# A change to a kernel

A Trainium2 kernel in Tile for eight cores. Each change is traced through the code before it is run; then its result is given, and at the end why.

## The inputs

From the reference program:

~~~python
D_MODEL = 4096
BATCH = 1
SEQ = 256
DEPTH = 1
MIX_WIDTH = D_MODEL
CONV_WIDTH = MIX_WIDTH // 2
ATTN_WIDTH = MIX_WIDTH - CONV_WIDTH
HEAD_DIM = 128
N_Q_HEADS = ATTN_WIDTH // HEAD_DIM
N_KV_HEADS = max(1, N_Q_HEADS // 4)
GQA_GROUP = N_Q_HEADS // N_KV_HEADS
KV_WIDTH = N_KV_HEADS * HEAD_DIM
WINDOW = 128
BLOCK = 128
DN_ALPHA = (2.0 * DEPTH) ** 0.25
DN_BETA = (8.0 * DEPTH) ** -0.25
LN_EPS = 1e-5
NEG_INF = -1e30
OFF_CB = 0
OFF_CC = OFF_CB + CONV_WIDTH
OFF_CH = OFF_CC + CONV_WIDTH
OFF_CZ = OFF_CH + CONV_WIDTH
OFF_Q = OFF_CZ + CONV_WIDTH
OFF_K = OFF_Q + ATTN_WIDTH
OFF_V = OFF_K + KV_WIDTH
OFF_AZ = OFF_V + KV_WIDTH
PROJ_WIDTH = OFF_AZ + ATTN_WIDTH
kernel_name = "hybrid_shortconv_swa_deepnorm_encoder"
_drawn_inputs = setup_float32
def setup_float32(seed: int = 0) -> dict:
    key = jax.random.key(0)
    ks = jax.random.split(key, 10)
    x = jax.random.normal(ks[0], (BATCH, SEQ, D_MODEL), jnp.float32)
    emb_ln_g = 1.0 + 0.02 * jax.random.normal(ks[1], (D_MODEL,), jnp.float32)
    emb_ln_b = 0.02 * jax.random.normal(ks[2], (D_MODEL,), jnp.float32)
    col_scale = (jnp.ones((PROJ_WIDTH,), jnp.float32)
                 .at[OFF_CH:OFF_CZ].set(DN_BETA)
                 .at[OFF_V:OFF_AZ].set(DN_BETA))
    w_in = (jax.random.normal(ks[3], (DEPTH, D_MODEL, PROJ_WIDTH), jnp.float32)
            * (D_MODEL ** -0.5) * col_scale)
    conv_w = jax.random.normal(ks[4], (DEPTH, 3, CONV_WIDTH), jnp.float32) * (3.0 ** -0.5)
    sink = 0.5 * jax.random.normal(ks[5], (DEPTH, N_Q_HEADS), jnp.float32)
    w_out = (jax.random.normal(ks[6], (DEPTH, MIX_WIDTH, D_MODEL), jnp.float32)
             * (MIX_WIDTH ** -0.5) * DN_BETA)
    ln_g = 1.0 + 0.02 * jax.random.normal(ks[7], (DEPTH, D_MODEL), jnp.float32)
    ln_b = 0.02 * jax.random.normal(ks[8], (DEPTH, D_MODEL), jnp.float32)
    return {"x": x, "emb_ln_g": emb_ln_g, "emb_ln_b": emb_ln_b, "w_in": w_in,
            "conv_w": conv_w, "sink": sink, "w_out": w_out, "ln_g": ln_g, "ln_b": ln_b}
def setup_float32(seed=0):
    import zlib
    import numpy as np
    out = dict(_drawn_inputs(seed))
    spreads = {}
    factors = {'emb_ln_g': 2.707, 'emb_ln_b': 2.752, 'sink': 64.0, 'ln_g': 7.968, 'ln_b': 7.991}
    for name, (base, spread) in spreads.items():
        noise = np.random.default_rng([zlib.crc32(name.encode()), seed]).standard_normal(out[name].shape)
        drawn = base * np.exp(spread * noise) if base else spread * noise
        out[name] = __import__('jax').numpy.asarray(drawn.astype(out[name].dtype))
    for name, factor in factors.items():
        out[name] = (out[name] * factor).astype(out[name].dtype)
    return out
def setup_inputs():
    return {k: jnp.asarray(v).astype(jnp.bfloat16) for k, v in setup_float32(0).items()}
~~~

## The kernel

This version passes the check below.

~~~python
import numpy as np
import concourse.bass as bass
import concourse.tile as tile
from concourse import masks, mybir
FP32 = mybir.dt.float32
BF16 = mybir.dt.bfloat16
ALU = mybir.AluOpType
ACTF = mybir.ActivationFunctionType
AX = mybir.AxisListType
D = 4096
S = 256
NCORES = 8
CW = 2048
KB = 16
OFF_CB, OFF_CC, OFF_CH, OFF_CZ = 0, 2048, 4096, 6144
OFF_Q, OFF_K, OFF_AZ = 8192, 10240, 11264
EPS = 1e-5
ALPHA = 2.0 ** 0.25
SCALE = 128 ** -0.5
GROUPS = [list(range(8))]
def input_shard_spec():
    return {}
def kernel(tc, ins, outs):
    nc = tc.nc
    x, w_in, w_out = ins["x"], ins["w_in"], ins["w_out"]
    out = outs[0]
    slopes = np.exp2(-8.0 * np.arange(1, 17, dtype=np.float32) / 16).astype(np.float32)
    pp = np.arange(128)[:, None, None]
    mm = np.arange(2)[None, :, None]
    kk = np.arange(256)[None, None, :]
    dist = np.abs(mm * 128 + pp - kk).astype(np.float32)
    negd = np.where(dist <= 128, -dist, -1e32).astype(np.float32)
    slope_t = nc.inline_tensor(slopes.reshape(8, 2), name="slopes_t")
    negd_t = nc.inline_tensor(negd.reshape(128, 512), name="negd_t")
    pid = nc.partition_id()
    with tc.sbuf_pool(name="big", bufs=1) as big, tc.sbuf_pool(
        name="wk", bufs=2
    ) as wk, tc.psum_pool(name="acc", bufs=6) as accp, tc.psum_pool(
        name="tp", bufs=2
    ) as tpp:
        xin = big.tile([128, 2, D], BF16, name="xin", tag="xin")
        wa = big.tile([128, KB, 2, 640], BF16, name="wa", tag="wab")
        wc = big.tile([128, KB, 2, 1024], BF16, name="wc")
        gbrow = big.tile([32, 256], BF16, name="gbrow")
        xv = x[0].rearrange("(m p) c -> p m c", p=128)
        qcol = pid * 256
        kvcol = (pid % 2) * 512 + (pid // 2) * 128
        wv = w_in[0].rearrange("(kb p e) c -> p kb e c", p=128, e=2)
        def load_x(c):
            nc.sync.dma_start(
                out=xin[:, :, c * 512 : (c + 1) * 512], in_=xv[:, :, c * 512 : (c + 1) * 512]
            )
        def load_w(eng, dst, c0, off, n, k0, k1):
            for e in range(2):
                eng.dma_start(
                    out=dst[:, k0:k1, e, c0 : c0 + n], in_=wv[:, k0:k1, e, bass.ds(off, n)]
                )
        def load_wa(k0, k1):
            load_w(nc.sync, wa, 0, OFF_Q + qcol, 256, k0, k1)
            load_w(nc.gpsimd, wa, 256, OFF_K + kvcol, 128, k0, k1)
            load_w(nc.sync, wa, 384, OFF_AZ + qcol, 256, k0, k1)
        load_x(0)
        nc.scalar.dma_start(out=gbrow[0:16, :], in_=ins["emb_ln_g"].rearrange("(k c) -> k c", k=16))
        nc.scalar.dma_start(out=gbrow[16:32, :], in_=ins["emb_ln_b"].rearrange("(k c) -> k c", k=16))
        load_wa(0, 2)
        load_x(1)
        load_wa(2, 4)
        for c in (2, 4, 6):
            load_x(c)
            load_x(c + 1)
            load_wa(2 * c, 2 * c + 4)
        for i, off in enumerate((OFF_CC, OFF_CH, OFF_CB, OFF_CZ)):
            for k0 in range(0, KB, 4):
                load_w(nc.sync, wc, i * 256, off + qcol, 256, k0, k0 + 4)
        identf = big.tile([128, 128], FP32, name="identf")
        masks.make_identity(nc, identf[:])
        identb = big.tile([128, 128], BF16, name="identb")
        nc.vector.tensor_copy(identb[:], identf[:])
        onesf = big.tile([128, 128], FP32, name="onesf")
        nc.vector.memset(onesf[:], 1.0)
        mhalf = big.tile([128, 2], FP32, name="mhalf")
        nc.vector.memset(mhalf[:], -0.5)
        negd_sb = big.tile([128, 512], FP32, name="negd_sb")
        nc.gpsimd.dma_start(out=negd_sb[:], in_=negd_t[:, :])
        slope_sb = big.tile([128, 2], FP32, name="slope_sb")
        nc.gpsimd.dma_start(out=slope_sb[:], in_=slope_t[bass.ds(pid, 1), :].broadcast_to([128, 2]))
        sink_sb = big.tile([128, 2], BF16, name="sink_sb")
        nc.gpsimd.dma_start(
            out=sink_sb[:], in_=ins["sink"][:, bass.ds(pid * 2, 2)].broadcast_to([128, 2])
        )
        sinkf = big.tile([128, 2], FP32, name="sinkf")
        nc.vector.tensor_copy(sinkf[:], sink_sb[:])
        cwb = big.tile([128, 2, 3], BF16, name="cwb")
        for j in range(2):
            nc.gpsimd.dma_start(
                out=cwb[:, j, :],
                in_=ins["conv_w"][0][:, bass.ds(pid * 256 + j * 128, 128)].rearrange("t p -> p t"),
                allow_slow_non_contiguous=True,
            )
        cwf = big.tile([128, 2, 3], FP32, name="cwf")
        nc.vector.tensor_copy(cwf[:], cwb[:])
        bc = {}
        for nm in ("emb_ln_g", "emb_ln_b"):
            t = big.tile([128, 512], BF16, name="bc_" + nm)
            nc.gpsimd.dma_start(
                out=t[:],
                in_=ins[nm].rearrange("(o c) -> o c", o=1)[:, bass.ds(pid * 512, 512)].broadcast_to([128, 512]),
            )
            bc[nm] = t
        for nm in ("ln_g", "ln_b"):
            t = big.tile([128, 512], BF16, name="bc_" + nm)
            nc.gpsimd.dma_start(
                out=t[:], in_=ins[nm][:, bass.ds(pid * 512, 512)].broadcast_to([128, 512])
            )
            bc[nm] = t
        xown = big.tile([128, 2, 512], BF16, name="xown")
        nc.gpsimd.dma_start(out=xown[:], in_=xv[:, :, bass.ds(pid * 512, 512)])
        bias_sb = big.tile([128, 2, 512], FP32, name="bias_sb")
        for j in range(2):
            nc.gpsimd.tensor_scalar(
                bias_sb[:, j, :], negd_sb[:], slope_sb[:, j : j + 1], None, op0=ALU.mult
            )
        hT = big.tile([128, KB, 2, 258], BF16, name="hT", tag="hT")
        gT = big.tile([128, KB, 2], FP32, name="gT")
        ps = tpp.tile([128, 512], FP32, name="tp")
        nc.tensor.transpose(ps[:, 0:32], gbrow[:].bitcast(FP32), identf[0:32, 0:32])
        gbT = ps[:, 0:32].bitcast(BF16).rearrange("p (w k e) -> p w k e", w=2, e=2)
        nc.vector.tensor_copy(gT[:], gbT[:, 0])
        nc.vector.tensor_copy(hT[:, :, :, 256], gbT[:, 0])
        nc.vector.tensor_copy(hT[:, :, :, 257], gbT[:, 1])
        cen = big.tile([128, 2], FP32, name="cen")
        stats = big.tile([128, 2, 8, 6], FP32, name="stats")
        csum = wk.tile([128, 2], FP32, name="csum")
        nc.vector.tensor_reduce(csum[:], xin[:, :, 0:128], axis=AX.X, op=ALU.add)
        nc.vector.tensor_scalar(cen[:], csum[:], 1.0 / 128, None, op0=ALU.mult)
        xc = xin
        acc = [accp.tile([128, 512], FP32, name="acc") for _ in range(5)]
        def center(c):
            for m in range(2):
                nc.vector.tensor_scalar(
                    xc[:, m, c * 512 : (c + 1) * 512],
                    xin[:, m, c * 512 : (c + 1) * 512],
                    cen[:, m : m + 1],
                    None,
                    op0=ALU.subtract,
                )
        def transp(kb):
            ps = tpp.tile([128, 512], FP32, name="tp")
            for m in range(2):
                nc.tensor.transpose(
                    ps[:, m * 128 : (m + 1) * 128],
                    xc[:, m, kb * 256 : (kb + 1) * 256].bitcast(FP32),
                    identf[:],
                )
            pv = ps[:, 0:256].bitcast(BF16).rearrange("p (t e) -> p t e", e=2)
            for e in range(2):
                nc.scalar.activation(
                    hT[:, kb, e, 0:256], pv[:, :, e], ACTF.Copy, scale=gT[:, kb, e : e + 1]
                )
        def mm1(kb):
            for e in range(2):
                for i in range(5):
                    nc.tensor.matmul(
                        acc[i][:, 0:258],
                        wa[:, kb, e, i * 128 : (i + 1) * 128],
                        hT[:, kb, e, :],
                        start=(kb == 0 and e == 0),
                        stop=(kb == KB - 1 and e == 1),
                    )
        for c in range(8):
            center(c)
            for kb in (2 * c, 2 * c + 1):
                transp(kb)
                if kb >= 1:
                    mm1(kb - 1)
            for m in range(2):
                nc.vector.bn_stats(stats[:, m, c, :], xc[:, m, c * 512 : (c + 1) * 512])
        mm1(KB - 1)
        mv = big.tile([128, 2, 2], FP32, name="mv")
        for m in range(2):
            nc.vector.bn_aggr(mv[:, m, :], stats[:, m])
        rstd = big.tile([128, 2], FP32, name="rstd")
        veps = wk.tile([128, 2], FP32, name="veps")
        nc.vector.tensor_scalar(veps[:], mv[:, :, 1], EPS, None, op0=ALU.add)
        nc.gpsimd.tensor_tensor(rstd[:], veps[:], mhalf[:], op=ALU.pow)
        diag = big.tile([128, 2, 2, 128], FP32, name="diag")
        for m in range(2):
            nc.vector.tensor_scalar(
                diag[:, 0, m, :], identf[:], mv[:, m, 0:1], -1.0, op0=ALU.mult, op1=ALU.mult
            )
            nc.vector.tensor_scalar(diag[:, 1, m, :], identf[:], rstd[:, m : m + 1], None, op0=ALU.mult)
        ps = tpp.tile([128, 512], FP32, name="tp")
        nc.tensor.matmul(
            ps[:], onesf[:], diag[:].rearrange("p a m t -> p (a m t)"), start=True, stop=True
        )
        sb = big.tile([128, 2, 256], FP32, name="sb")
        nc.scalar.activation(sb[:].rearrange("p a t -> p (a t)"), ps[:], ACTF.Copy)
        def evac(ps, tag):
            gb = wk.tile([128, 2], FP32, name="gb", bufs=4)
            nc.scalar.activation(gb[:], ps[:, 256:258], ACTF.Copy)
            u = wk.tile([128, 256], FP32, name="u", bufs=2)
            nc.vector.scalar_tensor_tensor(
                u[:], sb[:, 0, :], gb[:, 0:1], ps[:, 0:256], op0=ALU.mult, op1=ALU.add
            )
            r = wk.tile([128, 256], FP32, name="r", bufs=3)
            nc.vector.tensor_tensor(r[:], u[:], sb[:, 1, :], op=ALU.mult)
            return r, gb[:, 1:2]
        qT = big.tile([128, 2, 256], BF16, name="qT")
        kvT = big.tile([128, 256], BF16, name="kvT")
        r, b = evac(acc[2], "kv")
        nc.vector.tensor_scalar(kvT[:], r[:], b, None, op0=ALU.add)
        kv_all = big.tile([128, 8, 256], BF16, name="kv_all")
        with tc.collective(replica_groups=GROUPS, shared_outs=[kv_all[:]], sems=1) as cc:
            inc = cc.remote_dma_broadcast_einops(
                kv_all[:], kvT[:], remote_sem=cc.sems[0], repeat="R p f -> S p R f"
            )
            cc.wait_inc(cc.sems[0], inc, acquire=[kv_all[:]])
        for j in range(2):
            r, b = evac(acc[j], "q")
            nc.vector.tensor_scalar(qT[:, j, :], r[:], b, None, op0=ALU.add)
        def silu_gate(r, b, dst):
            th = wk.tile([128, 256], FP32, name="th", bufs=1)
            z = wk.tile([128, 256], FP32, name="zz", bufs=1)
            nc.vector.tensor_scalar(z[:], r[:], b, None, op0=ALU.add)
            nc.scalar.activation(th[:], z[:], ACTF.Tanh, scale=0.5)
            nc.vector.scalar_tensor_tensor(dst, th[:], 1.0, z[:], op0=ALU.add, op1=ALU.mult)
        gaz = big.tile([128, 2, 256], FP32, name="gaz")
        for j in range(2):
            r, b = evac(acc[3 + j], "az")
            silu_gate(r, b, gaz[:, j, :])
        wo = big.tile([128, 32, 512], BF16, name="wo", tag="wab")
        wov = w_out[0].rearrange("(kt p) c -> p kt c", p=128)
        for k0 in (16, 20, 24, 28, 0, 4, 8, 12):
            nc.sync.dma_start(
                out=wo[:, k0 : k0 + 4, :], in_=wov[:, k0 : k0 + 4, bass.ds(pid * 512, 512)]
            )
        def conv_mm(i, j):
            a = accp.tile([128, 512], FP32, name="acc")
            for kb in range(KB):
                for e in range(2):
                    nc.tensor.matmul(
                        a[:, 0:258],
                        wc[:, kb, e, i * 256 + j * 128 : i * 256 + (j + 1) * 128],
                        hT[:, kb, e, :],
                        start=(kb == 0 and e == 0),
                        stop=(kb == KB - 1 and e == 1),
                    )
            return a
        cvc = [None, None]
        hh = [None, None]
        for j in range(2):
            r, b = evac(conv_mm(0, j), "cc")
            t = wk.tile([128, 256], FP32, name="cc_sb")
            nc.vector.tensor_scalar(t[:], r[:], b, None, op0=ALU.add)
            cvc[j] = t
        kT = big.tile([128, 256], BF16, name="kT")
        vT = big.tile([128, 256], BF16, name="vT")
        nc.vector.tensor_copy(kT[:], kv_all[:, bass.ds((pid // 2) * 2, 1), :].rearrange("p o f -> p (o f)"))
        nc.vector.tensor_copy(vT[:], kv_all[:, bass.ds((pid // 2) * 2 + 1, 1), :].rearrange("p o f -> p (o f)"))
        vtok = big.tile([128, 2, 128], BF16, name="vtok")
        ps = tpp.tile([128, 512], FP32, name="tp")
        psb = ps[:].bitcast(BF16)
        for kblk in range(2):
            nc.tensor.transpose(
                psb[:, kblk * 128 : (kblk + 1) * 128], vT[:, kblk * 128 : (kblk + 1) * 128], identb[:]
            )
        nc.scalar.activation(vtok[:].rearrange("p a d -> p (a d)"), psb[:, 0:256], ACTF.Copy)
        s_sb = bias_sb[:].rearrange("p j (m k) -> p j m k", m=2)
        for j in range(2):
            ps = tpp.tile([128, 512], FP32, name="tp")
            for m in range(2):
                nc.tensor.matmul(
                    ps[:, m * 256 : (m + 1) * 256],
                    qT[:, j, m * 128 : (m + 1) * 128],
                    kT[:],
                    start=True,
                    stop=True,
                )
            nc.vector.scalar_tensor_tensor(
                bias_sb[:, j, :], ps[:], SCALE, bias_sb[:, j, :], op0=ALU.mult, op1=ALU.add
            )
        mx = big.tile([128, 2, 2], FP32, name="mx")
        nc.vector.tensor_reduce(
            mx[:].rearrange("p j m -> p (j m)"), s_sb.rearrange("p j m k -> p (j m) k"), axis=AX.X, op=ALU.max
        )
        nm = big.tile([128, 2, 2], FP32, name="nm")
        esum = big.tile([128, 2, 2], FP32, name="esum")
        esink = big.tile([128, 2, 2], FP32, name="esink")
        pbf = big.tile([128, 2, 2, 256], BF16, name="pbf")
        for j in range(2):
            nc.vector.tensor_scalar(
                nm[:, j, :], mx[:, j, :], sinkf[:, j : j + 1], -1.0, op0=ALU.max, op1=ALU.mult
            )
        for j in range(2):
            nc.scalar.activation(esink[:, j, :], nm[:, j, :], ACTF.Exp, bias=sinkf[:, j : j + 1])
            for m in range(2):
                nc.scalar.activation(
                    pbf[:, j, m, :],
                    s_sb[:, j, m, :],
                    ACTF.Exp,
                    bias=nm[:, j, m : m + 1],
                    accum_out=esum[:, j, m : m + 1],
                )
        den = big.tile([128, 2, 2], FP32, name="den")
        nc.vector.tensor_tensor(den[:], esum[:], esink[:], op=ALU.add)
        rden = big.tile([128, 2, 2], FP32, name="rden")
        nc.vector.reciprocal(rden[:], den[:])
        for j in range(2):
            for m in range(2):
                nc.vector.tensor_scalar(
                    pbf[:, j, m, :], pbf[:, j, m, :], rden[:, j, m : m + 1], 0.5, op0=ALU.mult, op1=ALU.mult
                )
        for j in range(2):
            r, b = evac(conv_mm(1, j), "ch")
            uu = wk.tile([128, 258], FP32, name="uu", bufs=1)
            nc.gpsimd.memset(uu[:], 0.0)
            nc.vector.scalar_tensor_tensor(uu[:, 1:257], r[:], b, cvc[j][:], op0=ALU.add, op1=ALU.mult)
            cv = wk.tile([128, 256], FP32, name="cv")
            nc.vector.tensor_scalar(
                cv[:], uu[:, 0:256], cwf[:, j, 0:1], None, op0=ALU.mult
            )
            nc.vector.scalar_tensor_tensor(cv[:], uu[:, 1:257], cwf[:, j, 1:2], cv[:], op0=ALU.mult, op1=ALU.add)
            nc.vector.scalar_tensor_tensor(cv[:], uu[:, 2:258], cwf[:, j, 2:3], cv[:], op0=ALU.mult, op1=ALU.add)
            cvc[j] = cv
        pT = big.tile([128, 2, 2, 256], BF16, name="pT")
        for j in range(2):
            ps = tpp.tile([128, 512], FP32, name="tp")
            psb = ps[:].bitcast(BF16)
            for kblk in range(2):
                for m in range(2):
                    nc.tensor.transpose(
                        psb[:, kblk * 256 + m * 128 : kblk * 256 + (m + 1) * 128],
                        pbf[:, j, m, kblk * 128 : (kblk + 1) * 128],
                        identb[:],
                    )
            nc.scalar.activation(pT[:, j].rearrange("p a q -> p (a q)"), psb[:, 0:512], ACTF.Copy)
        yA = big.tile([128, 2, 256], BF16, name="yA")
        ps = tpp.tile([128, 512], FP32, name="tp")
        for j in range(2):
            for kblk in range(2):
                nc.tensor.matmul(
                    ps[:, j * 256 : (j + 1) * 256],
                    vtok[:, kblk, :],
                    pT[:, j, kblk, :],
                    start=(kblk == 0),
                    stop=(kblk == 1),
                )
        nc.vector.tensor_tensor(
            yA[:].rearrange("p j q -> p (j q)"), ps[:], gaz[:].rearrange("p j q -> p (j q)"), op=ALU.mult
        )
        y_all = big.tile([128, 4, 8, 256], BF16, name="y_all", tag="xin")
        def gather_y(k, n, src):
            dst = y_all[:, k : k + n]
            with tc.collective(replica_groups=GROUPS, shared_outs=[dst], sems=n) as cc:
                for a in range(n):
                    inc = cc.remote_dma_broadcast_einops(
                        y_all[:, k + a], src[a], remote_sem=cc.sems[a], repeat="R p f -> S p R f"
                    )
                for a in range(n):
                    cc.wait_inc(cc.sems[a], inc, acquire=[y_all[:, k + a]])
        gather_y(0, 2, [yA[:, 0, :], yA[:, 1, :]])
        for j in range(2):
            r, b = evac(conv_mm(2, j), "cb")
            h = wk.tile([128, 256], FP32, name="hcb")
            nc.vector.scalar_tensor_tensor(h[:], r[:], b, cvc[j][:], op0=ALU.add, op1=ALU.mult)
            hh[j] = h
        for j in range(2):
            r, b = evac(conv_mm(3, j), "cz")
            gz = wk.tile([128, 256], FP32, name="gz", bufs=1)
            silu_gate(r, b, gz[:])
            yC = wk.tile([128, 256], BF16, name="yC")
            nc.vector.scalar_tensor_tensor(yC[:], gz[:], 0.5, hh[j][:], op0=ALU.mult, op1=ALU.mult)
            gather_y(2 + j, 1, [yC[:]])
        hres = big.tile([128, 2, 512], FP32, name="hres")
        mean = big.tile([128, 2], FP32, name="mean")
        nc.gpsimd.tensor_tensor(mean[:], mv[:, :, 0], cen[:], op=ALU.add)
        rsa = big.tile([128, 2], FP32, name="rsa")
        nc.gpsimd.tensor_scalar(rsa[:], rstd[:], ALPHA, None, op0=ALU.mult)
        ab = big.tile([128, 512], FP32, name="ab")
        nc.gpsimd.tensor_scalar(ab[:], bc["emb_ln_b"][:], ALPHA, None, op0=ALU.mult)
        for m in range(2):
            nc.gpsimd.tensor_scalar(
                hres[:, m, :], xown[:, m, :], mean[:, m : m + 1], rsa[:, m : m + 1], op0=ALU.subtract, op1=ALU.mult
            )
            nc.gpsimd.tensor_tensor(hres[:, m, :], hres[:, m, :], bc["emb_ln_g"][:], op=ALU.mult)
            nc.gpsimd.tensor_tensor(hres[:, m, :], hres[:, m, :], ab[:], op=ALU.add)
        zp = [accp.tile([128, 512], FP32, name="acc") for _ in range(2)]
        def mm3(m, k, start, stop):
            for r_ in range(8):
                nc.tensor.matmul(
                    zp[m][:],
                    y_all[:, k, r_, m * 128 : (m + 1) * 128],
                    wo[:, (16, 17, 0, 1)[k] + 2 * r_, :],
                    start=start and r_ == 0,
                    stop=stop and r_ == 7,
                )
        for m in range(2):
            mm3(m, 0, True, False)
            mm3(m, 1, False, False)
        for m in range(2):
            mm3(m, 2, False, False)
        o_all = big.tile([128, 2, 8, 512], BF16, name="o_all", tag="hT")
        for m in range(2):
            mm3(m, 3, False, True)
            z = big.tile([128, 512], FP32, name=f"z{m}")
            nc.vector.tensor_tensor(z[:], zp[m][:], hres[:, m, :], op=ALU.add)
            st = big.tile([128, 6], FP32, name=f"st{m}")
            nc.vector.bn_stats(st[:], z[:])
            st_all = big.tile([128, 8, 6], FP32, name=f"st_all{m}")
            with tc.collective(replica_groups=GROUPS, shared_outs=[st_all[:]], sems=1) as cc:
                inc = cc.remote_dma_broadcast_einops(
                    st_all[:], st[:], remote_sem=cc.sems[0], repeat="R p f -> S p R f"
                )
                cc.wait_inc(cc.sems[0], inc, acquire=[st_all[:]])
            mvz = big.tile([128, 2], FP32, name=f"mvz{m}")
            nc.vector.bn_aggr(mvz[:], st_all[:].rearrange("p r f -> p (r f)"))
            vz = big.tile([128, 1], FP32, name=f"vz{m}")
            nc.vector.tensor_scalar(vz[:], mvz[:, 1:2], EPS, None, op0=ALU.add)
            rz = big.tile([128, 1], FP32, name=f"rz{m}")
            nc.gpsimd.tensor_tensor(rz[:], vz[:], mhalf[:, 0:1], op=ALU.pow)
            t = big.tile([128, 512], FP32, name=f"t{m}", tag="t")
            nc.vector.scalar_tensor_tensor(
                t[:], z[:], mvz[:, 0:1], bc["ln_g"][:], op0=ALU.subtract, op1=ALU.mult
            )
            o = big.tile([128, 512], BF16, name=f"o{m}")
            nc.vector.scalar_tensor_tensor(o[:], t[:], rz[:], bc["ln_b"][:], op0=ALU.mult, op1=ALU.add)
            with tc.collective(replica_groups=GROUPS, shared_outs=[o_all[:, m]], sems=1) as cc:
                inc = cc.remote_dma_broadcast_einops(
                    o_all[:, m], o[:], remote_sem=cc.sems[0], repeat="R p f -> S p R f"
                )
                cc.wait_inc(cc.sems[0], inc, acquire=[o_all[:, m]])
            nc.sync.dma_start(
                out=out[0, m * 128 : (m + 1) * 128, :], in_=o_all[:, m].rearrange("p r f -> p (r f)")
            )
~~~

## The check

Each version is built for the chip and then run in the instruction-level simulator with its race detector on. The run must end, and the outputs must be finite and agree with the reference within bounds. A version can fail by a data race, a semaphore race, a deadlock, NaN or inf, wrong values, a read of memory that it has not written, or a refusal by the build. The simulator fills memory that was never written with NaN and refuses most reads of bytes that still belong to an earlier tile. Tile gives a tile its slot at its first write; tiles of one tag take their slots in the order in which the code first writes them, while other ready work may be reordered; a deadlock over slots is found when the kernel is built.

## Change 1, to the kernel above

~~~diff
--- before.py
+++ after.py
@@ -8,18 +8,22 @@
 ACTF = mybir.ActivationFunctionType
 AX = mybir.AxisListType
 D = 4096
-S = 256
-NCORES = 8
-CW = 2048
-KB = 16
+KT = 32
 OFF_CB, OFF_CC, OFF_CH, OFF_CZ = 0, 2048, 4096, 6144
 OFF_Q, OFF_K, OFF_AZ = 8192, 10240, 11264
 EPS = 1e-5
 ALPHA = 2.0 ** 0.25
 SCALE = 128 ** -0.5
 GROUPS = [list(range(8))]
+ALL = ("core_a", "core_b", "hbm")
 def input_shard_spec():
-    return {}
+    return {
+        "sink": (None, ALL),
+        "conv_w": (None, None, ALL),
+        "ln_g": (None, ALL),
+        "ln_b": (None, ALL),
+        "w_out": (None, None, ALL),
+    }
 def kernel(tc, ins, outs):
     nc = tc.nc
     x, w_in, w_out = ins["x"], ins["w_in"], ins["w_out"]
@@ -32,73 +36,63 @@
     negd = np.where(dist <= 128, -dist, -1e32).astype(np.float32)
     slope_t = nc.inline_tensor(slopes.reshape(8, 2), name="slopes_t")
     negd_t = nc.inline_tensor(negd.reshape(128, 512), name="negd_t")
-    pid = nc.partition_id()
     with tc.sbuf_pool(name="big", bufs=1) as big, tc.sbuf_pool(
         name="wk", bufs=2
     ) as wk, tc.psum_pool(name="acc", bufs=6) as accp, tc.psum_pool(
         name="tp", bufs=2
     ) as tpp:
-        xin = big.tile([128, 2, D], BF16, name="xin", tag="xin")
-        wa = big.tile([128, KB, 2, 640], BF16, name="wa", tag="wab")
-        wc = big.tile([128, KB, 2, 1024], BF16, name="wc")
-        gbrow = big.tile([32, 256], BF16, name="gbrow")
+        xin = big.tile([128, 8, 2, 512], BF16, name="xin", tag="xin")
         xv = x[0].rearrange("(m p) c -> p m c", p=128)
+        def load_x(eng, c, a=0, b=512):
+            eng.dma_start(out=xin[:, c, :, a:b], in_=xv[:, :, c * 512 + a : c * 512 + b])
+        gbrow = big.tile([64, 128], BF16, name="gbrow")
+        load_x(nc.scalar, 0)
+        nc.scalar.dma_start(out=gbrow[0:32, :], in_=ins["emb_ln_g"].rearrange("(k c) -> k c", k=32))
+        nc.scalar.dma_start(out=gbrow[32:64, :], in_=ins["emb_ln_b"].rearrange("(k c) -> k c", k=32))
+        warm = big.tile([128, 512], BF16, name="warm")
+        nc.vector.memset(warm[:], 0.0)
+        ident = big.tile([128, 128], BF16, name="ident")
+        masks.make_identity(nc, ident[:])
+        pid = nc.partition_id()
         qcol = pid * 256
         kvcol = (pid % 2) * 512 + (pid // 2) * 128
-        wv = w_in[0].rearrange("(kb p e) c -> p kb e c", p=128, e=2)
-        def load_x(c):
-            nc.sync.dma_start(
-                out=xin[:, :, c * 512 : (c + 1) * 512], in_=xv[:, :, c * 512 : (c + 1) * 512]
-            )
-        def load_w(eng, dst, c0, off, n, k0, k1):
-            for e in range(2):
-                eng.dma_start(
-                    out=dst[:, k0:k1, e, c0 : c0 + n], in_=wv[:, k0:k1, e, bass.ds(off, n)]
-                )
-        def load_wa(k0, k1):
-            load_w(nc.sync, wa, 0, OFF_Q + qcol, 256, k0, k1)
-            load_w(nc.gpsimd, wa, 256, OFF_K + kvcol, 128, k0, k1)
-            load_w(nc.sync, wa, 384, OFF_AZ + qcol, 256, k0, k1)
-        load_x(0)
-        nc.scalar.dma_start(out=gbrow[0:16, :], in_=ins["emb_ln_g"].rearrange("(k c) -> k c", k=16))
-        nc.scalar.dma_start(out=gbrow[16:32, :], in_=ins["emb_ln_b"].rearrange("(k c) -> k c", k=16))
-        load_wa(0, 2)
-        load_x(1)
-        load_wa(2, 4)
-        for c in (2, 4, 6):
-            load_x(c)
-            load_x(c + 1)
-            load_wa(2 * c, 2 * c + 4)
+        wv = w_in[0].rearrange("(kt p) c -> p kt c", p=128)
+        def load_w(dst, off, n, k0, k1):
+            nc.sync.dma_start(out=dst[:, k0:k1, :], in_=wv[:, k0:k1, bass.ds(off, n)])
+        wq = big.tile([128, KT, 256], BF16, name="wq", tag="wq")
+        wkv = big.tile([128, KT, 128], BF16, name="wkv")
+        waz = big.tile([128, KT, 256], BF16, name="waz", tag="waz")
+        wconv = [big.tile([128, KT, 256], BF16, name=f"wc{i}") for i in range(4)]
+        for c in range(8):
+            if c:
+                load_x(nc.sync, c)
+            load_w(wq, OFF_Q + qcol, 256, 4 * c, 4 * c + 4)
+            load_w(waz, OFF_AZ + qcol, 256, 4 * c, 4 * c + 4)
+            load_w(wkv, OFF_K + kvcol, 128, 4 * c, 4 * c + 4)
         for i, off in enumerate((OFF_CC, OFF_CH, OFF_CB, OFF_CZ)):
-            for k0 in range(0, KB, 4):
-                load_w(nc.sync, wc, i * 256, off + qcol, 256, k0, k0 + 4)
-        identf = big.tile([128, 128], FP32, name="identf")
-        masks.make_identity(nc, identf[:])
-        identb = big.tile([128, 128], BF16, name="identb")
-        nc.vector.tensor_copy(identb[:], identf[:])
-        onesf = big.tile([128, 128], FP32, name="onesf")
-        nc.vector.memset(onesf[:], 1.0)
+            for k0 in range(0, KT, 8):
+                load_w(wconv[i], off + qcol, 256, k0, k0 + 8)
         mhalf = big.tile([128, 2], FP32, name="mhalf")
         nc.vector.memset(mhalf[:], -0.5)
-        negd_sb = big.tile([128, 512], FP32, name="negd_sb")
+        epst = big.tile([128, 1], FP32, name="epst")
+        nc.vector.memset(epst[:], EPS)
+        negd_sb = big.tile([128, 512], FP32, name="negd_sb", tag="negd")
         nc.gpsimd.dma_start(out=negd_sb[:], in_=negd_t[:, :])
         slope_sb = big.tile([128, 2], FP32, name="slope_sb")
         nc.gpsimd.dma_start(out=slope_sb[:], in_=slope_t[bass.ds(pid, 1), :].broadcast_to([128, 2]))
         sink_sb = big.tile([128, 2], BF16, name="sink_sb")
-        nc.gpsimd.dma_start(
-            out=sink_sb[:], in_=ins["sink"][:, bass.ds(pid * 2, 2)].broadcast_to([128, 2])
-        )
+        nc.gpsimd.dma_start(out=sink_sb[:], in_=ins["sink"][:, :].broadcast_to([128, 2]))
         sinkf = big.tile([128, 2], FP32, name="sinkf")
-        nc.vector.tensor_copy(sinkf[:], sink_sb[:])
+        nc.gpsimd.tensor_copy(sinkf[:], sink_sb[:])
         cwb = big.tile([128, 2, 3], BF16, name="cwb")
         for j in range(2):
             nc.gpsimd.dma_start(
                 out=cwb[:, j, :],
-                in_=ins["conv_w"][0][:, bass.ds(pid * 256 + j * 128, 128)].rearrange("t p -> p t"),
+                in_=ins["conv_w"][0][:, j * 128 : (j + 1) * 128].rearrange("t p -> p t"),
                 allow_slow_non_contiguous=True,
             )
         cwf = big.tile([128, 2, 3], FP32, name="cwf")
-        nc.vector.tensor_copy(cwf[:], cwb[:])
+        nc.gpsimd.tensor_copy(cwf[:], cwb[:])
         bc = {}
         for nm in ("emb_ln_g", "emb_ln_b"):
             t = big.tile([128, 512], BF16, name="bc_" + nm)
@@ -109,92 +103,95 @@
             bc[nm] = t
         for nm in ("ln_g", "ln_b"):
             t = big.tile([128, 512], BF16, name="bc_" + nm)
-            nc.gpsimd.dma_start(
-                out=t[:], in_=ins[nm][:, bass.ds(pid * 512, 512)].broadcast_to([128, 512])
-            )
+            nc.gpsimd.dma_start(out=t[:], in_=ins[nm][:, :].broadcast_to([128, 512]))
             bc[nm] = t
-        xown = big.tile([128, 2, 512], BF16, name="xown")
+        xown = big.tile([128, 2, 512], BF16, name="xown", tag="xown")
         nc.gpsimd.dma_start(out=xown[:], in_=xv[:, :, bass.ds(pid * 512, 512)])
         bias_sb = big.tile([128, 2, 512], FP32, name="bias_sb")
         for j in range(2):
             nc.gpsimd.tensor_scalar(
                 bias_sb[:, j, :], negd_sb[:], slope_sb[:, j : j + 1], None, op0=ALU.mult
             )
-        hT = big.tile([128, KB, 2, 258], BF16, name="hT", tag="hT")
-        gT = big.tile([128, KB, 2], FP32, name="gT")
-        ps = tpp.tile([128, 512], FP32, name="tp")
-        nc.tensor.transpose(ps[:, 0:32], gbrow[:].bitcast(FP32), identf[0:32, 0:32])
-        gbT = ps[:, 0:32].bitcast(BF16).rearrange("p (w k e) -> p w k e", w=2, e=2)
-        nc.vector.tensor_copy(gT[:], gbT[:, 0])
-        nc.vector.tensor_copy(hT[:, :, :, 256], gbT[:, 0])
-        nc.vector.tensor_copy(hT[:, :, :, 257], gbT[:, 1])
+        acc = [accp.tile([128, 512], FP32, name="acc") for _ in range(5)]
+        for i in range(7):
+            nc.tensor.matmul(acc[4][:], warm[:, 0:128], warm[:], start=True, stop=True)
+        hT = big.tile([128, KT, 258], BF16, name="hT")
+        gT = big.tile([128, KT], FP32, name="gT")
+        ps = tpp.tile([128, 1024], BF16, name="tp")
+        nc.tensor.transpose(ps[:, 0:64], gbrow[:], ident[0:64, 0:64])
+        nc.vector.tensor_copy(gT[:], ps[:, 0:32])
+        nc.vector.tensor_copy(hT[:, :, 256:258], ps[:, 0:64].rearrange("p (w k) -> p k w", w=2))
         cen = big.tile([128, 2], FP32, name="cen")
         stats = big.tile([128, 2, 8, 6], FP32, name="stats")
-        csum = wk.tile([128, 2], FP32, name="csum")
-        nc.vector.tensor_reduce(csum[:], xin[:, :, 0:128], axis=AX.X, op=ALU.add)
+        csum = big.tile([128, 2], FP32, name="csum")
+        nc.vector.tensor_reduce(csum[:], xin[:, 0, :, 0:128], axis=AX.X, op=ALU.add)
         nc.vector.tensor_scalar(cen[:], csum[:], 1.0 / 128, None, op0=ALU.mult)
         xc = xin
-        acc = [accp.tile([128, 512], FP32, name="acc") for _ in range(5)]
         def center(c):
             for m in range(2):
                 nc.vector.tensor_scalar(
-                    xc[:, m, c * 512 : (c + 1) * 512],
-                    xin[:, m, c * 512 : (c + 1) * 512],
-                    cen[:, m : m + 1],
-                    None,
-                    op0=ALU.subtract,
-                )
-        def transp(kb):
-            ps = tpp.tile([128, 512], FP32, name="tp")
-            for m in range(2):
-                nc.tensor.transpose(
-                    ps[:, m * 128 : (m + 1) * 128],
-                    xc[:, m, kb * 256 : (kb + 1) * 256].bitcast(FP32),
-                    identf[:],
-                )
-            pv = ps[:, 0:256].bitcast(BF16).rearrange("p (t e) -> p t e", e=2)
-            for e in range(2):
+                    xc[:, c, m, :], xin[:, c, m, :], cen[:, m : m + 1], None, op0=ALU.subtract
+                )
+        def transp(c):
+            ps = tpp.tile([128, 1024], BF16, name="tp")
+            for k in range(4):
+                for m in range(2):
+                    nc.tensor.transpose(
+                        ps[:, k * 256 + m * 128 : k * 256 + (m + 1) * 128],
+                        xc[:, c, m, k * 128 : (k + 1) * 128],
+                        ident[:],
+                    )
+            for k in range(4):
                 nc.scalar.activation(
-                    hT[:, kb, e, 0:256], pv[:, :, e], ACTF.Copy, scale=gT[:, kb, e : e + 1]
-                )
-        def mm1(kb):
-            for e in range(2):
-                for i in range(5):
+                    hT[:, 4 * c + k, 0:256],
+                    ps[:, k * 256 : (k + 1) * 256],
+                    ACTF.Copy,
+                    scale=gT[:, 4 * c + k : 4 * c + k + 1],
+                )
+        wtiles = [wq[:, :, 0:128], wq[:, :, 128:256], wkv[:, :, :], waz[:, :, 0:128], waz[:, :, 128:256]]
+        def mm1(c):
+            for k in range(4 * c, 4 * c + 4):
+                for i in (0, 1, 3, 4, 2):
                     nc.tensor.matmul(
                         acc[i][:, 0:258],
-                        wa[:, kb, e, i * 128 : (i + 1) * 128],
-                        hT[:, kb, e, :],
-                        start=(kb == 0 and e == 0),
-                        stop=(kb == KB - 1 and e == 1),
+                        wtiles[i][:, k, :],
+                        hT[:, k, :],
+                        start=(k == 0),
+                        stop=(k == KT - 1),
                     )
         for c in range(8):
             center(c)
-            for kb in (2 * c, 2 * c + 1):
-                transp(kb)
-                if kb >= 1:
-                    mm1(kb - 1)
-            for m in range(2):
-                nc.vector.bn_stats(stats[:, m, c, :], xc[:, m, c * 512 : (c + 1) * 512])
-        mm1(KB - 1)
+            transp(c)
+            if c >= 1:
+                mm1(c - 1)
+            for m in range(2):
+                nc.vector.bn_stats(stats[:, m, c, :], xc[:, c, m, :])
+        mm1(7)
         mv = big.tile([128, 2, 2], FP32, name="mv")
         for m in range(2):
             nc.vector.bn_aggr(mv[:, m, :], stats[:, m])
-        rstd = big.tile([128, 2], FP32, name="rstd")
-        veps = wk.tile([128, 2], FP32, name="veps")
+        srow = big.tile([128, 2, 2], FP32, name="srow")
+        rstd = srow[:, 1, :]
+        veps = big.tile([128, 2], FP32, name="veps")
         nc.vector.tensor_scalar(veps[:], mv[:, :, 1], EPS, None, op0=ALU.add)
-        nc.gpsimd.tensor_tensor(rstd[:], veps[:], mhalf[:], op=ALU.pow)
-        diag = big.tile([128, 2, 2, 128], FP32, name="diag")
-        for m in range(2):
-            nc.vector.tensor_scalar(
-                diag[:, 0, m, :], identf[:], mv[:, m, 0:1], -1.0, op0=ALU.mult, op1=ALU.mult
-            )
-            nc.vector.tensor_scalar(diag[:, 1, m, :], identf[:], rstd[:, m : m + 1], None, op0=ALU.mult)
-        ps = tpp.tile([128, 512], FP32, name="tp")
-        nc.tensor.matmul(
-            ps[:], onesf[:], diag[:].rearrange("p a m t -> p (a m t)"), start=True, stop=True
-        )
-        sb = big.tile([128, 2, 256], FP32, name="sb")
-        nc.scalar.activation(sb[:].rearrange("p a t -> p (a t)"), ps[:], ACTF.Copy)
+        nc.gpsimd.tensor_tensor(rstd, veps[:], mhalf[:], op=ALU.pow)
+        nc.vector.tensor_scalar(srow[:, 0, :], mv[:, :, 0], -1.0, None, op0=ALU.mult)
+        shl = big.tile([128, 2, 2, 2], BF16, name="shl")
+        nc.vector.tensor_copy(shl[:, 0], srow[:])
+        nc.vector.tensor_tensor(shl[:, 1], srow[:], shl[:, 0], op=ALU.subtract)
+        sb = big.tile([128, 2, 256], FP32, name="sb", tag="sb")
+        pst = tpp.tile([128, 512], FP32, name="tp")
+        for a in range(2):
+            for m in range(2):
+                for h in range(2):
+                    nc.tensor.matmul(
+                        pst[:, a * 256 + m * 128 : a * 256 + (m + 1) * 128],
+                        shl[:, h, a, m : m + 1].broadcast_to([128, 128]),
+                        ident[:],
+                        start=(h == 0),
+                        stop=(h == 1),
+                    )
+        nc.scalar.activation(sb[:].rearrange("p a t -> p (a t)"), pst[:], ACTF.Copy)
         def evac(ps, tag):
             gb = wk.tile([128, 2], FP32, name="gb", bufs=4)
             nc.scalar.activation(gb[:], ps[:, 256:258], ACTF.Copy)
@@ -205,16 +202,26 @@
             r = wk.tile([128, 256], FP32, name="r", bufs=3)
             nc.vector.tensor_tensor(r[:], u[:], sb[:, 1, :], op=ALU.mult)
             return r, gb[:, 1:2]
+        kv_all = big.tile([128, 8, 256], BF16, name="kv_all")
+        y_all = big.tile([128, 4, 8, 256], BF16, name="y_all", tag="xin")
+        st_all = [big.tile([128, 8, 2, 6], FP32, name=f"st_all{m}") for m in range(2)]
+        o_all = big.tile([128, 2, 8, 512], BF16, name="o_all")
+        coll = tc.collective(
+            replica_groups=GROUPS,
+            shared_outs=[kv_all[:], y_all[:], st_all[0][:], st_all[1][:], o_all[:]],
+            sems=11,
+        )
+        cc = coll.__enter__()
+        nsem = iter(cc.sems)
+        def gather(dst, src):
+            s = next(nsem)
+            inc = cc.remote_dma_broadcast_einops(dst, src, remote_sem=s, repeat="R p f -> S p R f")
+            cc.wait_inc(s, inc, acquire=[dst])
         qT = big.tile([128, 2, 256], BF16, name="qT")
         kvT = big.tile([128, 256], BF16, name="kvT")
         r, b = evac(acc[2], "kv")
         nc.vector.tensor_scalar(kvT[:], r[:], b, None, op0=ALU.add)
-        kv_all = big.tile([128, 8, 256], BF16, name="kv_all")
-        with tc.collective(replica_groups=GROUPS, shared_outs=[kv_all[:]], sems=1) as cc:
-            inc = cc.remote_dma_broadcast_einops(
-                kv_all[:], kvT[:], remote_sem=cc.sems[0], repeat="R p f -> S p R f"
-            )
-            cc.wait_inc(cc.sems[0], inc, acquire=[kv_all[:]])
+        gather(kv_all[:], kvT[:])
         for j in range(2):
             r, b = evac(acc[j], "q")
             nc.vector.tensor_scalar(qT[:, j, :], r[:], b, None, op0=ALU.add)
@@ -228,23 +235,22 @@
         for j in range(2):
             r, b = evac(acc[3 + j], "az")
             silu_gate(r, b, gaz[:, j, :])
-        wo = big.tile([128, 32, 512], BF16, name="wo", tag="wab")
+        woA = big.tile([128, 16, 512], BF16, name="woA", tag="wq")
+        woC = big.tile([128, 16, 512], BF16, name="woC", tag="waz")
         wov = w_out[0].rearrange("(kt p) c -> p kt c", p=128)
         for k0 in (16, 20, 24, 28, 0, 4, 8, 12):
-            nc.sync.dma_start(
-                out=wo[:, k0 : k0 + 4, :], in_=wov[:, k0 : k0 + 4, bass.ds(pid * 512, 512)]
-            )
+            wt = woA if k0 >= 16 else woC
+            nc.sync.dma_start(out=wt[:, k0 % 16 : k0 % 16 + 4, :], in_=wov[:, k0 : k0 + 4, :])
         def conv_mm(i, j):
             a = accp.tile([128, 512], FP32, name="acc")
-            for kb in range(KB):
-                for e in range(2):
-                    nc.tensor.matmul(
-                        a[:, 0:258],
-                        wc[:, kb, e, i * 256 + j * 128 : i * 256 + (j + 1) * 128],
-                        hT[:, kb, e, :],
-                        start=(kb == 0 and e == 0),
-                        stop=(kb == KB - 1 and e == 1),
-                    )
+            for k in range(KT):
+                nc.tensor.matmul(
+                    a[:, 0:258],
+                    wconv[i][:, k, j * 128 : (j + 1) * 128],
+                    hT[:, k, :],
+                    start=(k == 0),
+                    stop=(k == KT - 1),
+                )
             return a
         cvc = [None, None]
         hh = [None, None]
@@ -258,11 +264,10 @@
         nc.vector.tensor_copy(kT[:], kv_all[:, bass.ds((pid // 2) * 2, 1), :].rearrange("p o f -> p (o f)"))
         nc.vector.tensor_copy(vT[:], kv_all[:, bass.ds((pid // 2) * 2 + 1, 1), :].rearrange("p o f -> p (o f)"))
         vtok = big.tile([128, 2, 128], BF16, name="vtok")
-        ps = tpp.tile([128, 512], FP32, name="tp")
-        psb = ps[:].bitcast(BF16)
+        psb = tpp.tile([128, 1024], BF16, name="tp")
         for kblk in range(2):
             nc.tensor.transpose(
-                psb[:, kblk * 128 : (kblk + 1) * 128], vT[:, kblk * 128 : (kblk + 1) * 128], identb[:]
+                psb[:, kblk * 128 : (kblk + 1) * 128], vT[:, kblk * 128 : (kblk + 1) * 128], ident[:]
             )
         nc.scalar.activation(vtok[:].rearrange("p a d -> p (a d)"), psb[:, 0:256], ACTF.Copy)
         s_sb = bias_sb[:].rearrange("p j (m k) -> p j m k", m=2)
@@ -324,14 +329,13 @@
             cvc[j] = cv
         pT = big.tile([128, 2, 2, 256], BF16, name="pT")
         for j in range(2):
-            ps = tpp.tile([128, 512], FP32, name="tp")
-            psb = ps[:].bitcast(BF16)
+            psb = tpp.tile([128, 1024], BF16, name="tp")
             for kblk in range(2):
                 for m in range(2):
                     nc.tensor.transpose(
                         psb[:, kblk * 256 + m * 128 : kblk * 256 + (m + 1) * 128],
                         pbf[:, j, m, kblk * 128 : (kblk + 1) * 128],
-                        identb[:],
+                        ident[:],
                     )
             nc.scalar.activation(pT[:, j].rearrange("p a q -> p (a q)"), psb[:, 0:512], ACTF.Copy)
         yA = big.tile([128, 2, 256], BF16, name="yA")
@@ -348,17 +352,21 @@
         nc.vector.tensor_tensor(
             yA[:].rearrange("p j q -> p (j q)"), ps[:], gaz[:].rearrange("p j q -> p (j q)"), op=ALU.mult
         )
-        y_all = big.tile([128, 4, 8, 256], BF16, name="y_all", tag="xin")
-        def gather_y(k, n, src):
-            dst = y_all[:, k : k + n]
-            with tc.collective(replica_groups=GROUPS, shared_outs=[dst], sems=n) as cc:
-                for a in range(n):
-                    inc = cc.remote_dma_broadcast_einops(
-                        y_all[:, k + a], src[a], remote_sem=cc.sems[a], repeat="R p f -> S p R f"
-                    )
-                for a in range(n):
-                    cc.wait_inc(cc.sems[a], inc, acquire=[y_all[:, k + a]])
-        gather_y(0, 2, [yA[:, 0, :], yA[:, 1, :]])
+        for j in range(2):
+            gather(y_all[:, j], yA[:, j, :])
+        hres = big.tile([128, 2, 512], FP32, name="hres")
+        mean = big.tile([128, 2], FP32, name="mean")
+        nc.gpsimd.tensor_tensor(mean[:], mv[:, :, 0], cen[:], op=ALU.add)
+        rsa = big.tile([128, 2], FP32, name="rsa")
+        nc.gpsimd.tensor_scalar(rsa[:], rstd, ALPHA, None, op0=ALU.mult)
+        ab = big.tile([128, 512], FP32, name="ab", tag="negd")
+        nc.gpsimd.tensor_scalar(ab[:], bc["emb_ln_b"][:], ALPHA, None, op0=ALU.mult)
+        for m in range(2):
+            nc.gpsimd.tensor_scalar(
+                hres[:, m, :], xown[:, m, :], mean[:, m : m + 1], rsa[:, m : m + 1], op0=ALU.subtract, op1=ALU.mult
+            )
+            nc.gpsimd.tensor_tensor(hres[:, m, :], hres[:, m, :], bc["emb_ln_g"][:], op=ALU.mult)
+            nc.gpsimd.tensor_tensor(hres[:, m, :], hres[:, m, :], ab[:], op=ALU.add)
         for j in range(2):
             r, b = evac(conv_mm(2, j), "cb")
             h = wk.tile([128, 256], FP32, name="hcb")
@@ -370,65 +378,64 @@
             silu_gate(r, b, gz[:])
             yC = wk.tile([128, 256], BF16, name="yC")
             nc.vector.scalar_tensor_tensor(yC[:], gz[:], 0.5, hh[j][:], op0=ALU.mult, op1=ALU.mult)
-            gather_y(2 + j, 1, [yC[:]])
-        hres = big.tile([128, 2, 512], FP32, name="hres")
-        mean = big.tile([128, 2], FP32, name="mean")
-        nc.gpsimd.tensor_tensor(mean[:], mv[:, :, 0], cen[:], op=ALU.add)
-        rsa = big.tile([128, 2], FP32, name="rsa")
-        nc.gpsimd.tensor_scalar(rsa[:], rstd[:], ALPHA, None, op0=ALU.mult)
-        ab = big.tile([128, 512], FP32, name="ab")
-        nc.gpsimd.tensor_scalar(ab[:], bc["emb_ln_b"][:], ALPHA, None, op0=ALU.mult)
-        for m in range(2):
-            nc.gpsimd.tensor_scalar(
-                hres[:, m, :], xown[:, m, :], mean[:, m : m + 1], rsa[:, m : m + 1], op0=ALU.subtract, op1=ALU.mult
-            )
-            nc.gpsimd.tensor_tensor(hres[:, m, :], hres[:, m, :], bc["emb_ln_g"][:], op=ALU.mult)
-            nc.gpsimd.tensor_tensor(hres[:, m, :], hres[:, m, :], ab[:], op=ALU.add)
+            gather(y_all[:, 2 + j], yC[:])
         zp = [accp.tile([128, 512], FP32, name="acc") for _ in range(2)]
-        def mm3(m, k, start, stop):
+        def mm3(m, k, a=0, b=512):
+            wt = woA if k < 2 else woC
             for r_ in range(8):
                 nc.tensor.matmul(
-                    zp[m][:],
+                    zp[m][:, a:b],
                     y_all[:, k, r_, m * 128 : (m + 1) * 128],
-                    wo[:, (16, 17, 0, 1)[k] + 2 * r_, :],
-                    start=start and r_ == 0,
-                    stop=stop and r_ == 7,
-                )
-        for m in range(2):
-            mm3(m, 0, True, False)
-            mm3(m, 1, False, False)
-        for m in range(2):
-            mm3(m, 2, False, False)
-        o_all = big.tile([128, 2, 8, 512], BF16, name="o_all", tag="hT")
-        for m in range(2):
-            mm3(m, 3, False, True)
-            z = big.tile([128, 512], FP32, name=f"z{m}")
-            nc.vector.tensor_tensor(z[:], zp[m][:], hres[:, m, :], op=ALU.add)
-            st = big.tile([128, 6], FP32, name=f"st{m}")
-            nc.vector.bn_stats(st[:], z[:])
-            st_all = big.tile([128, 8, 6], FP32, name=f"st_all{m}")
-            with tc.collective(replica_groups=GROUPS, shared_outs=[st_all[:]], sems=1) as cc:
-                inc = cc.remote_dma_broadcast_einops(
-                    st_all[:], st[:], remote_sem=cc.sems[0], repeat="R p f -> S p R f"
-                )
-                cc.wait_inc(cc.sems[0], inc, acquire=[st_all[:]])
+                    wt[:, (k % 2) + 2 * r_, a:b],
+                    start=(k == 0 and r_ == 0),
+                    stop=(k == 3 and r_ == 7),
+                )
+        zz = [big.tile([128, 512], FP32, name=f"z{m}") for m in range(2)]
+        st = [big.tile([128, 2, 6], FP32, name=f"st{m}") for m in range(2)]
+        def add_res(m, a):
+            sl = slice(a * 256, (a + 1) * 256)
+            nc.vector.tensor_tensor(zz[m][:, sl], zp[m][:, sl], hres[:, m, sl], op=ALU.add)
+            nc.vector.bn_stats(st[m][:, a, :], zz[m][:, sl])
+        def finish(m):
+            gather(
+                st_all[m][:].rearrange("p r a f -> p r (a f)"), st[m][:].rearrange("p a f -> p (a f)")
+            )
+            zg = big.tile([128, 512], FP32, name=f"zg{m}", tag="sb")
+            nc.vector.tensor_tensor(zg[:], zz[m][:], bc["ln_g"][:], op=ALU.mult)
             mvz = big.tile([128, 2], FP32, name=f"mvz{m}")
-            nc.vector.bn_aggr(mvz[:], st_all[:].rearrange("p r f -> p (r f)"))
-            vz = big.tile([128, 1], FP32, name=f"vz{m}")
-            nc.vector.tensor_scalar(vz[:], mvz[:, 1:2], EPS, None, op0=ALU.add)
+            nc.vector.bn_aggr(mvz[:], st_all[m][:].rearrange("p r a f -> p (r a f)"))
+            sd = big.tile([128, 1], FP32, name=f"sd{m}")
+            nc.scalar.activation(sd[:], mvz[:, 1:2], ACTF.Sqrt, bias=epst[:])
+            nmean = big.tile([128, 1], FP32, name=f"nmean{m}")
+            nc.vector.tensor_scalar(nmean[:], mvz[:, 0:1], -1.0, None, op0=ALU.mult)
             rz = big.tile([128, 1], FP32, name=f"rz{m}")
-            nc.gpsimd.tensor_tensor(rz[:], vz[:], mhalf[:, 0:1], op=ALU.pow)
-            t = big.tile([128, 512], FP32, name=f"t{m}", tag="t")
-            nc.vector.scalar_tensor_tensor(
-                t[:], z[:], mvz[:, 0:1], bc["ln_g"][:], op0=ALU.subtract, op1=ALU.mult
-            )
             o = big.tile([128, 512], BF16, name=f"o{m}")
-            nc.vector.scalar_tensor_tensor(o[:], t[:], rz[:], bc["ln_b"][:], op0=ALU.mult, op1=ALU.add)
-            with tc.collective(replica_groups=GROUPS, shared_outs=[o_all[:, m]], sems=1) as cc:
-                inc = cc.remote_dma_broadcast_einops(
-                    o_all[:, m], o[:], remote_sem=cc.sems[0], repeat="R p f -> S p R f"
-                )
-                cc.wait_inc(cc.sems[0], inc, acquire=[o_all[:, m]])
+            for a in range(2):
+                sl = slice(a * 256, (a + 1) * 256)
+                nc.vector.scalar_tensor_tensor(
+                    zg[:, sl], bc["ln_g"][:, sl], nmean[:], zg[:, sl], op0=ALU.mult, op1=ALU.add
+                )
+                if a == 0:
+                    nc.vector.reciprocal(rz[:], sd[:])
+                nc.vector.scalar_tensor_tensor(
+                    o[:, sl], zg[:, sl], rz[:], bc["ln_b"][:, sl], op0=ALU.mult, op1=ALU.add
+                )
+            gather(o_all[:, m], o[:])
             nc.sync.dma_start(
                 out=out[0, m * 128 : (m + 1) * 128, :], in_=o_all[:, m].rearrange("p r f -> p (r f)")
             )
+        for k in range(3):
+            mm3(0, k)
+        for k in range(2):
+            mm3(1, k)
+        mm3(0, 3)
+        add_res(0, 0)
+        add_res(0, 1)
+        finish(0)
+        mm3(1, 2)
+        mm3(1, 3, 0, 256)
+        add_res(1, 0)
+        mm3(1, 3, 256, 512)
+        add_res(1, 1)
+        finish(1)
+        coll.__exit__(None, None, None)
~~~

### Trace

1. Hunks in order.
 - Constants and `input_shard_spec`: `KT = 32`; `sink`, `conv_w`, `ln_g`, `ln_b`, `w_out` become per-core slices.
 - Loads: `xin` is chunk-major; `wa` becomes `wq`, `wkv`, `waz`; `wc` becomes four tiles; `warm`, `ident`, `epst` are new.
 - `gbrow` is [64,128]; bf16 transposes replace fp32 bitcasts; `hT` loses its tag.
 - Statistics broadcast: `srow`, `shl`, eight matmuls into `pst`; `diag` and `onesf` go.
 - One collective spans all gathers, with 11 semaphores; `y_all`, `st_all`, `o_all` are declared early.
 - `woA` takes tag "wq", `woC` "waz", `ab` "negd", `zg` "sb".
 - The tail is split into `mm3`, `add_res`, `finish`.

2. Do sharded slices keep their sizes? `sink` gives 16/8 = 2 columns, `conv_w` 2048/8 = 256, `ln_g` and `w_out` 4096/8 = 512. The reads `ins["sink"][:, :]`, `j * 128 : (j + 1) * 128` and `wov[:, k0 : k0 + 4, :]` match. `emb_ln_g` and `emb_ln_b` remain whole and are still sliced by `pid`. The order of shards over cores is decided outside the printed lines; no mismatch is visible.

3. Is the contraction layout consistent? `wv` is now "(kt p) c", so row k*128+p lies at [p,k]. `transp(c)` puts columns c*512+k*128 into `hT[:, 4*c+k]`, the same rows. For c=0, hT indices are 0..3; c=3 gives 12..15; c=7 gives 28..31. `gbrow` has row k for columns k*128 onward; its transpose gives partition p, column k, so `gT[:, k]` agrees. `hT[:, :, 256:258]` gets "p (w k) -> p k w": column 256 is g, 257 is b, as `evac` expects.

4. Are the PSUM shapes legal? [128,1024] bf16 and [128,512] fp32 are both 2048 bytes, one bank. Tags acc (6) and tp (2) fill eight banks. Eight transposes in `transp` occupy columns 0..1023, each an even unit-step run; the Trainium skill's PSUM page says such pairs land at their own addresses. Nothing accumulates there.

5. Can the eight `pst` matmuls lose a partial sum? The skill's PSUM page says a first matmul clears the bits of the whole bank. For (a=0,m=0), h=0 starts columns 0..127 and h=1 adds at once; (a=0,m=1) then clears the bits but not the data of the finished columns. The last, (1,1), does 384..511. No group is open when the next starts. `shl[:,1]` is the rounding remainder, so the sum restores nearly fp32 accuracy. The broadcast stationary times identity yields out[i,t] = value[t], as `sb` needs.

6. Do seven warm matmuls disturb `acc[4]`? `warm` is memset first, and `mm1` restarts that bank with `start=(k == 0)`. Closed.

7. Are there enough semaphores, and is each used once? `gather` draws one: kv 1, y 2+2, then two per `finish` = 4; total 9 of 11. Each increment belongs to one wait, acquired for its own region.

8. Does early sharing of `y_all` deadlock over tag "xin"? The readers of `xin` are center, transposes and `bn_stats`, all before `coll.__enter__()`; `xown` is a separate tile. Release needs nothing inside the collective. `woA` and `woC` need `wq` and `waz` free, whose last readers are in `mm1(7)`. `ab` follows the two bias multiplies. `zg0` follows the last `evac` read of `sb`; `zg1` follows `finish(0)`.

9. Is the tail arithmetic right? `mm3(1,3,0,256)` adds to columns opened by k=0 at full width, then 256..512 follows. `add_res(1, 0)` reads that bank between them; Tile orders same-bank access of two engines. Per rank two halves of 256 enter `bn_aggr`, 16 equal groups. `zg` becomes (z - mean)*ln_g, then times `rz` plus `ln_b`. `rz` is written at a=0 before its first use. Operands are legal: GpSimd touches only SBUF, DMA never touches PSUM.

10. Does it still fit? `o_all` no longer shares with `hT`, so 16384 bytes are added, while `diag`, `t`, `ab` and the fp32 constants return only about 7 KiB. Bytes per partition, small tiles padded to 32:
 - xin/y_all 16384, gbrow 256, warm 1024, ident 256: 17920.
 - wq, wkv, waz 40960, wconv 65536: 124416.
 - mhalf, epst 64; negd 2048; slope, sink_sb, sinkf, cwb, cwf 160: 126688.
 - bc 4096, xown 2048, bias_sb 4096: 136928.
 - hT 16512, gT 128, cen 32, stats 384, csum, mv, srow, veps, shl 160: 154144.
 - sb 2048, kv_all 4096, st_all 768, o_all 16384: 177440.
 - qT 1024, kvT 512, gaz 2048, kT and vT 1024, vtok 512: 182560.
 - mx, nm, esum, esink 128, pbf 2048, den, rden 64, pT 2048, yA 1024: 187872.
 - hres 4096, mean, rsa 64, z 4096, st 128, mvz, sd, nmean, rz 256, o 2048: 198560.

11. The pool `wk`: gb 128, u 2048, r 3072, th 1024, zz 1024, cc_sb 2048, uu 1056, cv 2048, hcb 2048, gz 1024, yC 1024: 16544. The two pools together need 215104 bytes. The Trainium skill's SBUF page gives 224 KiB active and about 208 KiB usable after the descriptor scratch, 212992 bytes. The excess is 2112 bytes.

12. Does the count agree with the passing version? Removing `o_all`, `warm`, `epst` and the doubled `st_all`, and adding back `identf`, `onesf`, `diag`, separate `ab` and `t`, gives roughly 204.5 thousand bytes, under 212992. So the same accounting admits the earlier kernel. Every tag in "big" keeps its slot through the whole body, and both pools are open together, so liveness does not reduce the sum.

13. Weighing: ordering, banks, semaphores and values close. The only fault found is space: 215104 against about 212992 bytes, fixed by `o_all` losing tag "hT". It would be met at the build on every schedule. The limit is stated as approximate, which leaves some room for a pass. The forecast is a refusal for lack of SBUF.

Verdict before the run: the build refuses it (chance of passing: 42 in 100).

### Result

The version was refused by the build.

~~~text
ValueError: Not enough space for pool "wk" with 16.15625 kb per partition, max_allocated=0 in MemoryType.SB. There was 13.9375 kb per partition left
Pool allocated at kernel.py:48
~~~

## Trying a fix

Steps 10, 11 and 13 found this fault: step 11's 16544 bytes for pool "wk" are the message's 16.15625 kb. Against 13.9375 kb left, 2.21875 kb or 2272 bytes are missing. Letting `hres` reuse the slot of the finished `bias_sb` returns 4096 bytes and keeps `o_all` separate.

~~~diff
--- before.py
+++ after.py
@@ -108,5 +108,5 @@
         xown = big.tile([128, 2, 512], BF16, name="xown", tag="xown")
         nc.gpsimd.dma_start(out=xown[:], in_=xv[:, :, bass.ds(pid * 512, 512)])
-        bias_sb = big.tile([128, 2, 512], FP32, name="bias_sb")
+        bias_sb = big.tile([128, 2, 512], FP32, name="bias_sb", tag="bias")
         for j in range(2):
             nc.gpsimd.tensor_scalar(
@@ -355,5 +355,5 @@
         for j in range(2):
             gather(y_all[:, j], yA[:, j, :])
-        hres = big.tile([128, 2, 512], FP32, name="hres")
+        hres = big.tile([128, 2, 512], FP32, name="hres", tag="bias")
         mean = big.tile([128, 2], FP32, name="mean")
         nc.gpsimd.tensor_tensor(mean[:], mv[:, :, 0], cen[:], op=ALU.add)
~~~

The shared slot leaves 18.03125 kb for "wk", 1824 bytes more than it needs. The last readers of `bias_sb` are the Exp activations, traced before `hres` is first written, and they need only the earlier kv gather, so no cycle over the slot arises. The remaining risk is a fault that the refused build hid, in the single collective with two unused semaphores or in the split tail matmuls. A pass is likelier than not. Chance of passing: 77 in 100.

The patched version stopped with an error in the simulator.

~~~text
concourse.bass_interp.WorkerFailure: Worker process crashed during simulation: 1 (exit code 1), 2 (exit code 1), 3 (exit code 1), 4 (exit code 1), 5 (exit code 1), 6 (exit code 1), 7 (exit code 1), 8 (exit code 1)
Worker 1 raised RuntimeError: I-1142: start=False matmul into acc_1047 outside an open accumulation group in that PSUM bank (none started, already stopped, or the data belongs to another group): missing start=True?
(The other workers' errors are in this exception's `raised`, and on stderr.)
~~~

### A second try, on top of the first

The first fault is gone: the version builds, and its simulation shows another fault that the refusal hid. Instruction I-1142 adds to `acc_1047` with no accumulation group open in its bank. The printed calls point to `zp[1]`. `mm3(1, 0)` opens its group at full width; `mm3(1, 3, 0, 256)` passes `stop=(k == 3 and r_ == 7)` on its last matmul and closes it. `mm3(1, 3, 256, 512)` then adds to that bank with `start=False`. Change 1's split set this off. Each half needs its own start and stop. A start in the same bank would clear the other half's bits, so each half gets its own tile. Delaying the stop would leave `add_res(1, 0)` reading an open group. The other chains stop only once at full length.

~~~diff
--- before.py
+++ after.py
@@ -380,10 +380,10 @@
             nc.vector.scalar_tensor_tensor(yC[:], gz[:], 0.5, hh[j][:], op0=ALU.mult, op1=ALU.mult)
             gather(y_all[:, 2 + j], yC[:])
-        zp = [accp.tile([128, 512], FP32, name="acc") for _ in range(2)]
+        zp = [accp.tile([128, 512], FP32, name="acc") for _ in range(3)]
         def mm3(m, k, a=0, b=512):
             wt = woA if k < 2 else woC
             for r_ in range(8):
                 nc.tensor.matmul(
-                    zp[m][:, a:b],
+                    zp[m + a // 256][:, a:b],
                     y_all[:, k, r_, m * 128 : (m + 1) * 128],
                     wt[:, (k % 2) + 2 * r_, a:b],
@@ -395,5 +395,5 @@
         def add_res(m, a):
             sl = slice(a * 256, (a + 1) * 256)
-            nc.vector.tensor_tensor(zz[m][:, sl], zp[m][:, sl], hres[:, m, sl], op=ALU.add)
+            nc.vector.tensor_tensor(zz[m][:, sl], zp[m * (1 + a)][:, sl], hres[:, m, sl], op=ALU.add)
             nc.vector.bn_stats(st[m][:, a, :], zz[m][:, sl])
         def finish(m):
@@ -428,10 +428,12 @@
             mm3(0, k)
         for k in range(2):
-            mm3(1, k)
+            mm3(1, k, 0, 256)
+            mm3(1, k, 256, 512)
         mm3(0, 3)
         add_res(0, 0)
         add_res(0, 1)
         finish(0)
-        mm3(1, 2)
+        mm3(1, 2, 0, 256)
+        mm3(1, 2, 256, 512)
         mm3(1, 3, 0, 256)
         add_res(1, 0)
~~~

`zp[1]` and `zp[2]` each get 32 matmuls with one start and one stop, and each half is read only after its stop. `zp[0]` keeps its full-width group. Three tiles fit the six slots of "acc", whose earlier users are freed by `evac`. No SBUF is added. The new indices give 0 for both halves of m=0 and 1 or 2 for m=1. A value error or race that the stopped simulation had not yet reported remains possible, but a pass is likelier. Chance of passing: 80 in 100.

The patched version passed the check.

The pass confirms both patches together; the second was not tested alone, and nothing was run on a chip. They remove both faults. The second is a breach of the simulator's rule on accumulation groups, so the second patch mends no value that a trn2 chip was shown to get wrong. The split is kept, at the price of 24 more matmuls and one more slot of "acc"; `hres` now waits for `bias_sb`. The first forecast's "18.03125 kb" is false: 13.9375 plus 4 is 17.9375. Its "need only the earlier kv gather" is too narrow: the Exp activations also need `qT`, `sinkf` and `nm`.

## Why change 1 failed

Both SBUF pools are open together, so their sum counts, and a pool must fit in what is left; the build states this rule. Before the change `tag="hT"` protected these lines: `o_all` took the slot of `hT`, and both pools came to about 204608 bytes, against 215104 after it.

The second rule comes from the simulator: for matmuls like those here, plain ones that write all 128 partitions, one with `start=False` needs an open accumulation group in its bank, and a stop on part of the columns closes the group for the whole bank. Before the change each `zp` tile had full-width matmuls and one stop, after its last addition. On trn2 itself the stop flag was measured to have no effect: the written-bits stay set until the next start in that bank and quadrant.

On a chip. The build refuses this version, so no program exists and nothing reaches a chip.

The trace in hindsight. The forecast of a refusal was right. Steps 10 and 11 decided it: the 198560 bytes for "big" and the 16544 for "wk" recount exactly.

Step 11's "The excess is 2112 bytes" is false: the build left 14272 bytes for "wk", so it is 2272. The gap of 160 bytes comes from taking an approximate limit as exact, and from something not printed. The message settles step 13's doubt whether that limit left room.

Step 9 found the tail correct because `mm3(1,3,0,256)` "adds to columns opened by k=0 at full width", and did not ask which matmul closes the group. Step 13's "ordering, banks, semaphores and values close" and "The only fault found is space" rest on that gap: the simulator refused the second half once the build was mended.

Step 8's list of the readers of `xin` omits the `tensor_reduce` into `csum`; it too precedes `coll.__enter__()`, so the conclusion stands. Step 5's "nearly fp32 accuracy" is too strong: two bf16 parts keep about 16 significant bits, against 24 in fp32. Step 2 rested on the unprinted assignment of shards to cores; the pass of the patched version bears it out, and with it the single collective.

To carry over. When a change drops the tag that let a large late tile reuse a dead tile's slot, add up every open SBUF pool in bytes, and treat the roughly 208 KiB limit as possibly a little smaller. When it splits the last matmuls of a PSUM chain by columns, check which of them stops the group and what still adds to that bank.
